# A change to a kernel

A Trainium2 kernel in Tile. Each change is traced through the code before it is run; then its result is given, and at the end why.

## The inputs

From the reference program:

~~~python
D_MODEL = 1024
BATCH = 1
SEQ = 512
DEPTH = 1
DEC_BATCH = 1
DEC_SEQ = 32
PAST_LEN = 128
CHUNK = 64
PLE_DIM = 256
M_HEADS = 4
M_INNER = 2 * D_MODEL
M_HD = M_INNER // M_HEADS
CONV_W = 4
H_EXPAND = 128
H_WIDTH = D_MODEL
H_HEADS = H_WIDTH // H_EXPAND
IN_SIZES = (M_INNER, M_INNER, M_INNER, M_HEADS, M_HEADS, H_WIDTH, H_WIDTH, H_WIDTH, H_WIDTH, D_MODEL, D_MODEL)
N_IN = 3 * M_INNER + 2 * M_HEADS + 4 * H_WIDTH + 2 * D_MODEL
EPS = 1e-6
kernel_name = 'mlstm_hgrn2_gated_stream_step'
_drawn_inputs = setup_inputs
def setup_inputs(seed: int = 0) -> dict:
    key = jax.random.key(seed)
    ks = jax.random.split(key, 32)
    nrm = lambda k, s, sc: jax.random.normal(k, s, jnp.float32) * sc
    return {
        'x_prompt': nrm(ks[0], (BATCH, SEQ, D_MODEL), 1.0),
        'x_sample': nrm(ks[1], (DEC_BATCH, DEC_SEQ, D_MODEL), 1.0),
        'state_conv': nrm(ks[2], (DEPTH, DEC_BATCH, CONV_W - 1, M_INNER), 1.0),
        'state_mlstm_C': nrm(ks[3], (DEPTH, DEC_BATCH, M_HEADS, M_HD, M_HD), 0.05),
        'state_mlstm_n': nrm(ks[4], (DEPTH, DEC_BATCH, M_HEADS, M_HD), 0.05),
        'state_mlstm_m': nrm(ks[5], (DEPTH, DEC_BATCH, M_HEADS), 1.0),
        'state_hgrn': nrm(ks[6], (DEPTH, DEC_BATCH, H_HEADS, H_EXPAND, H_EXPAND), 0.1),
        'p_prompt': nrm(ks[7], (DEPTH, BATCH, SEQ, PLE_DIM), 1.0),
        'p_sample': nrm(ks[8], (DEPTH, DEC_BATCH, DEC_SEQ, PLE_DIM), 1.0),
        'norm_g': 1.0 + nrm(ks[9], (DEPTH, D_MODEL), 0.1),
        'w_in': nrm(ks[10], (DEPTH, D_MODEL, N_IN), D_MODEL ** -0.5),
        'b_ig': nrm(ks[11], (DEPTH, M_HEADS), 0.1),
        'b_fg': jnp.linspace(3.0, 6.0, M_HEADS)[None, :] + nrm(ks[12], (DEPTH, M_HEADS), 0.1),
        'conv_w': nrm(ks[13], (DEPTH, CONV_W, M_INNER), CONV_W ** -0.5),
        'conv_b': nrm(ks[14], (DEPTH, M_INNER), 0.02),
        'w_qm': nrm(ks[15], (DEPTH, M_HEADS, M_HD, M_HD), M_HD ** -0.5),
        'w_km': nrm(ks[16], (DEPTH, M_HEADS, M_HD, M_HD), M_HD ** -0.5),
        'mnorm_g': 1.0 + nrm(ks[17], (DEPTH, M_INNER), 0.1),
        'm_skip': 1.0 + nrm(ks[18], (DEPTH, M_INNER), 0.1),
        'w_brm': nrm(ks[19], (DEPTH, M_INNER, D_MODEL), M_INNER ** -0.5),
        'hgrn_lb': nrm(ks[20], (DEPTH + 1, H_WIDTH), 0.1),
        'hnorm_g': 1.0 + nrm(ks[21], (DEPTH, H_WIDTH), 0.1),
        'w_brh': nrm(ks[22], (DEPTH, H_WIDTH, D_MODEL), H_WIDTH ** -0.5),
        'w_out': nrm(ks[23], (DEPTH, D_MODEL, D_MODEL), D_MODEL ** -0.5),
        'w_ple': nrm(ks[24], (DEPTH, PLE_DIM, D_MODEL), PLE_DIM ** -0.5),
        'w_pg': nrm(ks[25], (DEPTH, D_MODEL, D_MODEL), D_MODEL ** -0.5),
        'final_g': 1.0 + nrm(ks[26], (D_MODEL,), 0.1),
    }
def setup_inputs(seed=0):
    import zlib
    import numpy as np
    out = dict(_drawn_inputs(seed))
    spreads = {}
    factors = {'state_hgrn': 8.0, 'm_skip': 3.442}
    for name, (base, spread) in spreads.items():
        noise = np.random.default_rng([zlib.crc32(name.encode()), seed]).standard_normal(out[name].shape)
        drawn = base * np.exp(spread * noise) if base else spread * noise
        out[name] = __import__('jax').numpy.asarray(drawn.astype(out[name].dtype))
    for name, factor in factors.items():
        out[name] = (out[name] * factor).astype(out[name].dtype)
    return out
~~~

## The kernel

This version passes the check below. Parts that the changes do not touch are left out, as marked.

~~~python
from contextlib import ExitStack, nullcontext
import numpy as np
import concourse.bass as bass
import concourse.tile as tile
from concourse import mybir
from concourse._compat import with_exitstack
F32 = mybir.dt.float32
F32R = mybir.dt.float32r
I32 = mybir.dt.int32
U8 = mybir.dt.uint8
AF = mybir.ActivationFunctionType
ALU = mybir.AluOpType
P = 128
D = 1024
KD = D // P
NS = 32
NP = 512
T = NS + NP
# ... lines 19 to 21 left out
KH = HD // P
HH = 8
NB = NP // P
VW = HD + 4
VH = VW // 2
EPS = 1e-6
NEG = -1e30
# ... lines 29 to 38 stand in the diff
NPIECE = 5
AHEAD = 3
SCRATCH = 1024
RAWAHEAD = 4
WQ = 256
BRCONV = 2
EARLY = 8
# ... lines 46 to 52 stand in the diff
V_FG, V_CW, V_CB, V_MG, V_SK, V_LB, V_HG, V_CS, V_GV = 0, 8, 72, 88, 104, 120, 136, 144, 192
NV = 195
@with_exitstack
def hybrid_step(ctx: ExitStack, tc: tile.TileContext, a, o):
    nc = tc.nc
    V, S, G, PE = nc.vector, nc.scalar, nc.gpsimd, nc.tensor
    cp = ctx.enter_context(tc.tile_pool(name="cp", bufs=1))
    wp = ctx.enter_context(tc.tile_pool(name="wp", bufs=NPIECE))
    xp = ctx.enter_context(tc.tile_pool(name="xp", bufs=KD // 2))
    sp = ctx.enter_context(tc.tile_pool(name="sp", bufs=NSLOT))
    tp = ctx.enter_context(tc.tile_pool(name="tp", bufs=2))
    pa = ctx.enter_context(tc.tile_pool(name="pa", bufs=2, space=bass.MemoryType.PSUM))
    dr = ctx.enter_context(tc.tile_pool(name="dr", bufs=1, space=bass.MemoryType.DRAM))
    pd = ctx.enter_context(tc.tile_pool(name="pd", bufs=4, space=bass.MemoryType.PSUM))
    def slot(name, dt=F32):
# ... lines 68 to 73 stand in the diff
        return ap.rearrange("p (a b) -> p a b", a=2)
    def phalves(name):
        return [pd.tile([P, 512], F32, tag="h", name=f"{name}{b}") for b in range(2)]
    def half(b):
        return slice(b * TH, (b + 1) * TH)
    def paux(name):
        return pa.tile([P, 2, 512], F32, tag="a", name=name)
    def split(src, name):
        hi, lo = slot(name + "h", F32R), slot(name + "l", F32R)
        S.copy(hi[:, :T], src)
        V.tensor_tensor(lo[:, :T], src, hi[:, :T].bitcast(F32), ALU.subtract)
        return hi, lo
    def pair_tile(name, ring):
        t = xp.tile([P, 2 * T], F32R, tag=f"x{ring}", name=name)
        return t[:, :T], t[:, T:]
    def psplit(src, name, ring):
        hi, lo = pair_tile(name, ring)
        S.copy(hi, src)
        V.tensor_tensor(lo, src, hi.bitcast(F32), ALU.subtract)
        return hi, lo
    def raw_piece(src, name):
        raw = wp.tile([P, WP], F32, tag="wr", name=name, bufs=NRAW)
        nc.sync.dma_start(raw[:, : src.shape[-1]], src)
        return raw
    made = {}
    def split_piece(raw, name, cols=WP, chunk=WP, eng=V):
        hi = wp.tile([P, WP], F32R, tag="wh", name=name + "h")
        lo = wp.tile([P, WP], F32R, tag="wl", name=name + "l")
        for c in range(0, cols, chunk):
            c = slice(c, min(c + chunk, cols))
# ... lines 104 to 112 left out
    def dense(w, off, step, m, xs, name):
        both = phalves(name)
        n = len(xs)
        for k, (xh, xl) in enumerate(xs):
            for j, (x, xx) in enumerate(((0, xh), (0, xl), (1, xh))):
                for b in range(2):
                    PE.matmul(
                        both[b][:m, :TH],
                        part(w, off + k * step, m, x),
# ... lines 122 to 125 left out
        return [t[:m, :TH] for t in both]
    def rsqrt(y, v, p, n, iters=3):
        t = small("rsq_t", [P, 8], I32)
        u = small("rsq_u", [P, 8])
        V.tensor_scalar(t[:p, :n], v.bitcast(I32), 1, None, ALU.logical_shift_right)
        V.tensor_scalar(y.bitcast(I32), t[:p, :n], -1, 0x5F3759DF, ALU.mult, ALU.add)
        for _ in range(iters):
# ... lines 133 to 135 left out
    vec = cp.tile([P, NV], F32, name="vec")
    def pick(out, op, base, chan, step, keep, fill):
        G.memset(out, keep)
        G.affine_select(
            out=out, in_=out, compare_op=op, fill=fill, base=base, pattern=[[step, P]], channel_multiplier=chan
# ... lines 141 to 148 stand in the diff
    for k in range(KD - 2):
        load(k)
        if k == 3:
            nc.sync.dma_start(vec, a["vec"])
    gv = vec[:MH, V_GV : V_GV + 3]
    ident = cp.tile([P, P], F32, name="ident")
    pick(ident, ALU.not_equal, 0, 1, -1, 0.0, 1.0)
    ones = cp.tile([P, 2], F32, name="ones")
    G.memset(ones, 1.0)
    zero4 = cp.tile([P, 4], F32, name="zero4")
    G.memset(zero4, 0.0)
    one4 = cp.tile([P, 4], F32, name="one4")
    G.memset(one4, 0.0)
    G.memset(one4[:, 0:1], 1.0)
    def vcol(i):
        return vec[:, i : i + 1]
    def rms_cols(acc, blocks, name, pc=None):
        pc = pc or paux(name + "pc")
        n = len(blocks)
        st = small("rms_s", [P, 8])
        V.memset(st[:, :n], 1.0)
        for i, (t0, m) in enumerate(blocks):
            PE.matmul(pc[:m, 0, 2 * i : 2 * i + 2], acc[:, t0 : t0 + m], ones, start=True, stop=True)
# ... lines 172 to 194 left out
    def conv_in(ft, acc, raw):
        ub = conv_tile(ft)
        for b, places in enumerate(conv_parts(ub)):
            for d, c in places:
                if raw:
                    V.tensor_tensor(d, acc[b][:, c], rb[:, b * TH + c.start : b * TH + c.stop], ALU.mult)
                else:
                    S.copy(d, acc[b][:, c])
        return ub
    def conv_scale(ub):
        for d, c in ((slice(3, 35), slice(0, NS)), (slice(38, 550), slice(NS, T))):
# ... lines 206 to 209 left out
    def steps(both, w, ks, off=0, step=P, m=P):
        for k in ks:
            for j, (x, xx) in enumerate(((0, x0[k][0]), (0, x0[k][1]), (1, x0[k][0]))):
                for b in range(2):
                    PE.matmul(
                        both[b][:m, :TH],
                        part(w, off + k * step, m, x),
# ... lines 217 to 220 left out
    uo = cp.tile([P, 16, 2, 3], F32, name="uo")
    ya_d = dr.tile([KD, P, T], F32, name="ya_d")
    ya = []
    st8 = [dict(ub=[], cc=[], cs=[], vt=[], z=[]) for _ in range(MH)]
    cmask = cp.tile([P, P], F32, name="cmask")
    pick(cmask, ALU.is_ge, 0, -1, 1, 0.0, NEG)
    anti = cp.tile([P, P], F32, name="anti")
    pick(anti, ALU.not_equal, 1 - P, 1, 1, 0.0, 1.0)
    cmask3 = cp.tile([3 * NS, NS], F32, name="cmask3")
    vone = cp.tile([3 * NS, 4], F32, name="vone")
    for i in range(3):
# ... lines 232 to 240 stand in the diff
    one, other = half(0), half(1)
    def xf_sums(k):
        ring = f"x{int(k in (1, 2))}"
        h = xp.tile([P, 4, TH], F32R, tag=ring, name=f"xfh{k}")
        l = xp.tile([P, 4, TH], F32R, tag=ring, name=f"xfl{k}")
        u = cp.tile([P, T], F32, tag="lm", name=f"xu{k}")
        x11, x12 = u[:, one], u[:, other]
        x21, x22 = (tp.tile([P, TH], F32, tag="half", name=f"xv{k}{b}", bufs=3) for b in range(2))
        (h1, l1), (h2, l2) = ([t.bitcast(F32) for t in xs[i]] for i in (k, k + KD // 2))
        V.tensor_tensor(u, h1, l1, ALU.add)
        for b, t in enumerate((x21, x22)):
# ... lines 252 to 256 left out
        S.copy(h[:, :2], two(u))
        V.tensor_tensor(l[:, :2], two(u), h[:, :2].bitcast(F32), ALU.subtract)
        S.copy(h[:, 2], x21)
        V.tensor_tensor(l[:, 2], x21, h[:, 2].bitcast(F32), ALU.subtract)
        S.mul(h[:, 3], x22, -1.0)
# ... lines 262 to 264 left out
    class One:
        def __init__(self, key, unit, cut, then):
            self.key, self.unit, self.cut, self.then = key, unit, cut, then
            self.ps = None
        def raws(self):
            return [(self.unit, 0), (self.unit, 1)]
        def blocks(self, times):
            return [
                (
                    times[i],
                    [(self.unit, i // 2)] if i % 2 == 0 else [],
                    self.prepare(i // 2) if i % 2 == 0 else None,
                    self.run(i),
                    [self.key] if i == 3 else [],
                )
                for i in range(4)
            ]
        def prepare(self, i):
            def make(raw):
                if i == 0:
                    self.w = []
                self.w.append(split_piece(raw[self.unit, i], f"wi{self.unit}{i}"))
            return make
        def run(self, i):
            def go():
                if i == 0:
                    self.ps = phalves(f"d{self.unit}")
                halves = (slice(0, self.cut), slice(self.cut, T))
                for k in (2 * i, 2 * i + 1):
                    xh, xl = xs[k]
                    for j, (x, xx) in enumerate(((0, xh), (0, xl), (1, xh))):
                        for b, c in enumerate(halves):
                            PE.matmul(
                                self.ps[b][:, : c.stop - c.start],
                                part(self.w, k * P, P, x),
                                xx[:, c],
                                start=(k == 0 and j == 0),
                                stop=(k == KD - 1 and j == 2),
                            )
                    if k == KD - 1:
                        self.then(self.ps)
                    yield
            return go
# ... lines 308 to 316 stand in the diff
        def blocks(self, times):
            a, b = self.unit, self.other
            k = self.keys
            return [
                (times[0], [(a, 0)], self.make("a11"), self.run("a11", 0, True, self.after1), []),
                (times[1], [(b, 0), (b, 1)], self.make("s2"), self.run("s2", 0, False, self.after6), []),
                (times[2], [(a, 1)], self.make("a12"), self.run("a12", 1, True, self.after2), []),
                (times[3], [], self.make("s3"), self.run("s3", 0, False, self.after7), []),
                (times[4], [], self.make("s1"), self.run("s1", 1, True, self.after5), []),
                (times[5], [], self.make("a22"), self.run("a22", 0, False, self.after4), [k[1]]),
                (times[6], [], self.make("s4"), self.run("s4", 1, False, self.after3), [k[0]]),
            ]
        def make(self, form):
            def go(raw):
                a, b = self.unit, self.other
                q = self.sums
                def add(name, x, y):
                    q[name] = wp.tile([P, WP], F32, tag="wu", name=f"w{name}{a}", bufs=NSUM)
# ... lines 335 to 378 left out
        def put(self, i, b, ps, t, how):
            with tc.high_priority():
                for d, c in self.tiles[i][1][b]:
                    if how == "add":
                        V.tensor_tensor(d, ps[:, c], t[:, c], ALU.add)
                    elif how == "minus":
                        V.scalar_tensor_tensor(d, ps[:, c], -1.0, t[:, c], ALU.mult, ALU.subtract)
                    else:
                        S.mul(d, ps[:, c], -1.0)
# ... lines 388 to 391 left out
        def after7(self, ps):
            self.keep("t167", ps)
            if self.late is not None:
                self.put(1, 1, self.late, self.t["t167"], "minus")
        def after2(self, ps):
            self.put(0, 0, ps, self.t["t1"], "add")
        def after5(self, ps):
            if "t167" in self.t:
                self.put(1, 1, ps, self.t["t167"], "minus")
            else:
                self.late = ps
        def after4(self, ps):
            self.put(1, 0, ps, None, "flip")
            self.thens[1](self.tiles[1][0])
        def after3(self, ps):
            self.put(0, 1, ps, self.t["t16"], "add")
            self.thens[0](self.tiles[0][0])
    def pair(what, f, unit, dest, then):
# ... lines 410 to 429 stand in the diff
            self.order = [b for *_, b in sorted(order, key=lambda x: x[:3])]
            for i, b in enumerate(self.order):
                for key in b[4]:
                    self.when[key] = 2 * (i + 1)
            self.loads = [r for b in self.order for r in b[1]]
            self.raw, self.loaded, self.made = {}, 0, 0
            self.rest = self.steps()
        def prepare(self, upto):
            while self.made < min(upto, len(self.order)):
# ... lines 439 to 444 left out
                if b[2]:
                    with tc.issue_after(self.behind.ins) if self.behind is not None else nullcontext():
                        b[2](self.raw)
                self.made += 1
        def steps(self):
            for i, b in enumerate(self.order):
                self.prepare(i + 1 + AHEAD)
                yield from b[3]()
        def to(self, n):
            while self.done < n:
                next(self.rest, None)
                self.done += 1
        def run(self, chain):
            for n in chain:
                self.to(self.done + n)
# ... lines 460 to 487 left out
    def fill(h):
        def value(f, t):
            st8[h]["vt"][f] = t
# ... lines 491 to 525 left out
        S.activation(fg, fg, AF.Identity, bias=gv[:, 1:2])
# ... lines 527 to 529 left out
        S.activation(e, e, AF.Ln, bias=1.0)
# ... lines 531 to 554 left out
        S.activation(em, em, AF.Exp, scale=-1.0)
# ... lines 556 to 589 left out
    def stage_decay(h):
        bc = tp.tile([P, T + NS], F32, tag="bc", name=f"bc{h}")
        nc.sync.dma_start(bc, nm_d[h : h + 1, :].to_broadcast([P, T + NS]))
        d01 = [slot(f"dm{h}0"), slot(f"dm{h}1")]
        d2 = slot(f"dm{h}2")
# ... lines 595 to 599 left out
        for j in range(NB):
            for i in range(j, NB):
                d = dj[j][:, (i - j) * P : (i - j + 1) * P]
                src = d if i == j else bc[:, NS + i * P : NS + (i + 1) * P]
                S.activation(d, src, AF.Exp, bias=col[:, combo[(j, i)], h : h + 1])
        decayed = S.activation(ds, ds, AF.Exp, bias=cols[:, 0, h : h + 1])
        wi = cp.tile([P, NS], F32, name=f"wi{h}")
        G.tensor_copy(wi, bc[:, T : T + NS])
        st8[h].update(dj=dj, ds=ds, wi=wi, decayed=decayed)
    def triple(src, name, after=None):
        t = small(name, [P, KH, 3, NS], bufs=1)
        for f in range(KH):
            with tc.issue_after(after.ins) if after is not None else nullcontext():
                last = G.tensor_copy(t[:, f], src[f][:, :NS].rearrange("p (o t) -> p o t", o=1).to_broadcast([P, 3, NS]))
        return t.rearrange("p f o t -> p f (o t)"), last
    def stage_k(h):
        cs = st8[h]["cs"]
        kf, ks = [], []
        for u in range(2):
# ... lines 619 to 625 stand in the diff
                    first = read
                kf.append(t)
                kh, kl = slot(f"kh{h}{u}{f}", F32R), slot(f"kl{h}{u}{f}", F32R)
                S.copy(kh[:, :NP], t[:, NS:T])
                V.tensor_tensor(kl[:, :NP], t[:, NS:T], kh[:, :NP].bitcast(F32), ALU.subtract)
                ks.append((kh, kl))
        ksm, copied = triple(kf, "ksm")
        st8[h].update(kf=kf, ks=ks, ksm=ksm, copied=copied)
        return first
    def stage_q(h, u):
        t = st8[h]
        if u == 0:
            t.update(qs=[], qf=small("qf", [P, KH * NS]), qw=small("qw", [P, KH, 2, NS], F32R))
        w = t.pop("wq", None) or weight(a["w_qm"][h, u], f"wq{h}{u}")
# ... lines 640 to 646 stand in the diff
                    read = S.copy(qh[:, half(b)], acc[b])
                    low = V.tensor_tensor(ql[:, half(b)], acc[b], qh[:, half(b)].bitcast(F32), ALU.subtract)
            t["qs"].append((qh, ql))
        if u:
            with tc.issue_after(read.ins):
                S.activation(small("silu", [1, 2]), ident[:1, :2], AF.Silu)
        return low
    def stage_scores(h):
        dj, ds, wi, ks, ksm, qs, qf, qw = (st8[h][k] for k in ("dj", "ds", "wi", "ks", "ksm", "qs", "qf", "qw"))
        for i in range(KH):
            qt = small("qt", [P, NS])
            G.tensor_tensor(qt, qf[:, i * NS : (i + 1) * NS], wi, ALU.mult)
            G.tensor_copy(qw[:, i, 0], qt)
            G.tensor_tensor(qw[:, i, 1], qt, qw[:, i, 0].bitcast(F32), ALU.subtract)
        sh2, sl2 = slot(f"sh2{h}", F32R), slot(f"sl2{h}", F32R)
        st = []
        for j in range(NB):
            pn = paux(f"sc{h}{j}")
            n = NP - j * P
            for f in range(KH):
                for i, (x, y) in enumerate(((0, 0), (0, 1), (1, 0))):
                    PE.matmul(
                        pn[:, 0, :n],
# ... lines 670 to 674 left out
            with tc.high_priority():
                V.tensor_tensor(dj[j], pn[:, 0, :n], dj[j], ALU.mult)
# ... lines 677 to 684 left out
        pn = paux(f"scs{h}")
# ... lines 686 to 699 left out
    def memory(h, f, kw, vv, pool=paux):
        pn = pool(f"C{h}{f}")
        pn = pn if isinstance(pn, list) else [pn[:, 0], pn[:, 1]]
# ... lines 703 to 719 left out
        yield
    kv_d = dr.tile([2 * NB, 2, P, VW], F32, name="kv_d")
    def mchain(h, pump):
        t = st8[h]
        kf, ksm, wi = t["kf"], t["ksm"], t["wi"]
        kw = []
        for b in range(NB):
            yield 4 if h else 1
            pt = paux(f"kt{h}{b}")
            for f in range(KH):
                PE.transpose(pt[:, 0, f * P : (f + 1) * P], kf[f][:, NS + b * P : NS + (b + 1) * P], ident)
            kh, kl = slot(f"kwh{h}{b}", F32R), slot(f"kwl{h}{b}", F32R)
            wc = col[:, 10 + b, h : h + 1]
            with tc.high_priority():
                S.mul(kh[:, :HD], pt[:, 0, :], wc)
                V.scalar_tensor_tensor(kl[:, :HD], pt[:, 0, :], wc, kh[:, :HD].bitcast(F32), ALU.mult, ALU.subtract)
            kw.append((kh, kl))
        yield 4 if h else 1
        pt = paux(f"kts{h}")
        for f in range(KH):
            PE.transpose(pt[: 3 * NS, 0, f * P : (f + 1) * P], ksm[:, f], ident)
        kws = small("kws", [3 * NS, HD], F32R, bufs=1)
        wc = cols[:, 1, h : h + 1]
        with tc.high_priority():
            S.mul(kws, pt[: 3 * NS, 0, :], wc)
            lo = slice(2 * NS, 3 * NS)
            V.scalar_tensor_tensor(kws[lo], pt[lo, 0, :], wc[lo], kws[lo].bitcast(F32), ALU.mult, ALU.subtract)
        c0 = [eslot(f"c0{h}{f}") for f in range(KH)]
# ... lines 748 to 755 stand in the diff
            return ch, cl
        if h:
            yield max(0, max(pump.when["v", f] for f in range(KH)) - pump.done)
        vt = t["vt"]
        vv = []
        for b in range(NB):
            yield 1
            pt = paux(f"vt{h}{b}")
            for f in range(KH):
                PE.transpose(pt[:, 0, f * P : (f + 1) * P], vt[f][:, NS + b * P : NS + (b + 1) * P], ident)
            vh, vl = slot(f"vh{h}{b}", F32R), slot(f"vl{h}{b}", F32R)
            with tc.high_priority():
                S.copy(vh[:, :HD], pt[:, 0, :])
                V.tensor_tensor(vl[:, :HD], pt[:, 0, :], vh[:, :HD].bitcast(F32), ALU.subtract)
            G.tensor_copy(vh[:, HD:VW], one4)
            G.tensor_copy(vl[:, HD:VW], zero4)
            vv.append((vh, vl))
        yield 1
        pt = paux(f"vts{h}")
# ... lines 775 to 777 left out
        vs = small("vs", [3 * NS, VW], F32R, bufs=1)
        with tc.high_priority():
            S.copy(vs[:, :HD], pt[: 3 * NS, 0, :])
        G.tensor_copy(vs[:, HD:VW], vone)
        lo = slice(NS, 2 * NS)
        with tc.high_priority():
            low = V.tensor_tensor(vs[lo, :HD], pt[lo, 0, :], vs[lo, :HD].bitcast(F32), ALU.subtract)
# ... lines 785 to 790 left out
        def new_memory(f, g):
            pn = pd.tile([P, 512], F32, tag="h", name=f"Cs{h}{f}{g}")
# ... lines 793 to 825 left out
        def sample():
            pn = paux(f"nm{h}{NB}")
            for f in range(KH):
                ch, cl = olds[f]
                last = f == KH - 1
# ... lines 831 to 851 left out
        for i in range(NB):
            if i == NB - 1:
                ysm = sample()
            pn = paux(f"nm{h}{i}")
# ... lines 856 to 893 left out
        hs = []
# ... lines 895 to 910 left out
    def stage_br(h):
        hs = st8[h]["hs"]
        for u in range(4):
            w = weight(a["w_brm"][h, u], f"wbm{h}{u}")
            for f in range(2):
                y = eslot(f"y{h}{u}{f}")[:, :T]
                if h:
                    nc.sync.dma_start(y, ya_d[u * 2 + f])
                acc = dense(w, f * P, 256, P, hs, f"ya{h}{u}{f}")
                for b in range(2):
                    if h == 0:
                        S.copy(y[:, half(b)], acc[b])
# ... lines 923 to 929 left out
    lb, lc = cp.tile([P, HH], F32, name="lb"), cp.tile([P, HH], F32, name="lc")
    def hgrn_bounds(decayed):
        l0, l1 = vec[:, V_LB : V_LB + HH], vec[:, V_LB + HH : V_LB + 2 * HH]
        lm, le = small("lbm", [P, HH]), small("lbe", [P, 2, HH])
# ... lines 934 to 938 left out
        def rest():
            V.tensor_tensor(lm, le[:, 0, :], le[:, 1, :], ALU.add)
            V.reciprocal(lm, lm)
            V.tensor_tensor(lb, le[:, 0, :], lm, ALU.mult)
            V.tensor_tensor(lc, le[:, 1, :], lm, ALU.mult)
        return rest
# ... lines 945 to 950 stand in the diff
                sxt.rearrange("p (o t) -> p o t", o=1).to_broadcast([P, 2, P]),
                float(c),
# ... lines 953 to 959 stand in the diff
        V.memset(warm, 0.0)
        wps = paux("warm")
        for _ in range(WARM):
            PE.matmul(wps[:, 0, :P], warm, warm, start=True, stop=True)
        acc = [phalves("u0"), phalves("u1")]
        pc = paux("r0pc")
        u2 = paux("u2")
        acc.append([u2[:, 0], u2[:, 1]])
# ... lines 968 to 970 left out
        for k in range(KD):
            t = xt[k]
            hi, lo = pair_tile(f"x0{k}", k // (KD // 2))
            g = t[:, T : T + 1]
            S.mul(hi, t[:, :T], g)
            V.scalar_tensor_tensor(lo, t[:, :T], g, hi.bitcast(F32), ALU.mult, ALU.subtract)
            x0.append((hi, lo))
            wf[k].append(split_piece(wf[k][0], f"wf{k}", NF * P))
# ... lines 979 to 981 left out
            sqk = slot(f"r0q{k}")[:, :T]
            if k not in (0, 2):
                S.activation(sqk, t[:, :T], AF.Square)
            else:
                G.tensor_tensor(sqk, t[:, :T], t[:, :T], ALU.mult)
            sq.append(sqk)
# ... lines 988 to 1062 left out
        def silu():
            f = len(cc)
            cc.append(conv_silu(f, cv[f]))
            hi, lo = slot(f"cs{f}h", F32R), slot(f"cs{f}l", F32R)
            S.copy(hi[:, :T], cc[f][:, :T])
            cs.append((hi, lo))
        def silu_low(f):
            hi, lo = cs[f]
# ... lines 1071 to 1086 left out
        for _ in range(GATED):
            next(gates)
    with tc.manual_schedule(engines={mybir.EngineType.PE}):
        for h in range(MH):
            if h:
                stage_decay(h)
            else:
                values_out()
                st8[0].update(vt=vt, cc=cc, cs=cs)
                pump = Pump(fill(0))
                pump.to(EARLY)
            stage_k(h)
            if h == 0:
                st8[0]["wq"] = weight(a["w_qm"][0, 0], "wq00")
                with tc.issue_after(made["wq001"][0].ins), tc.issue_after(made["wk011"][1].ins):
                    *_, (nm_d, *rows) = gates
# ... lines 1103 to 1108 left out
            if h == 0:
                pump.behind = low
            else:
                pump = Pump(fill(h))
                pump.to(2)
# ... lines 1114 to 1119 left out
            pump.run(mchain(h, pump))
            pump.end()
            if h < MH - 1:
                last = stage_br(h)
            if h == 0:
                with tc.issue_after(last.ins):
                    lmask = level_masks()
    nc.scalar.dma_start(o["u"], uo)
# ... lines 1128 to 1161 stand in the diff
            )
        def value(h, t):
            hs[h]["ii"] = t
        def gate(h, t):
            S.activation(t[:, :T], t[:, :T], AF.Silu)
            hs[h]["gg"] = t
        def merge_a(f, t):
            S.activation(t[:, :T], t[:, :T], AF.Sigmoid)
            y = slot(f"ya{f}")[:, :T]
            nc.sync.dma_start(y, ya_d[f])
            V.tensor_tensor(y, y, t[:, :T], ALU.mult)
            yas[f] = y
        def merge_b(f, t):
# ... lines 1175 to 1197 stand in the diff
        for li, c in enumerate(LEVELS):
            smp = c < NS
            n = HB if smp else NA
            km = tp.tile([P, NA], F32, tag="vs", name=f"km{h}{c}", bufs=1)
            S.copy(
# ... lines 1203 to 1209 stand in the diff
                    pn[:, 0, b * P : (b + 1) * P],
                    km[:, b * P : (b + 1) * P],
                    view(qq, b * P, ((2 * c, P // (2 * c)), (HB + c, 2), (1, c))),
                    start=True,
                    stop=True,
                )
# ... lines 1216 to 1255 stand in the diff
            G.tensor_tensor(
                aa[:, j],
                at[:, :NA].rearrange("p (b t) -> p b t", b=2),
                tri[:, j : j + 1, :].to_broadcast([P, 2, P]),
# ... lines 1260 to 1265 stand in the diff
        G.memset(kit, 0.0)
# ... lines 1267 to 1280 stand in the diff
            PE.matmul(pu[:, 0, c], kt[:, c], it[:, c], start=True, stop=True)
        PE.matmul(pu[:, 1, :P], kts, its, start=True, stop=True)
        sb = tf
        S.copy(sb[:, :P], pu[:, 0, :P])
        for b, ti in ((1, 0), (2, 2), (3, 3)):
            V.scalar_tensor_tensor(
                sb[:, b * P : (b + 1) * P],
                sb[:, (b - 1) * P : b * P],
                told[:, ti : ti + 1],
                pu[:, 0, b * P : (b + 1) * P],
                ALU.mult,
                ALU.add,
            )
        nc.sync.dma_start(o["Sp"][h], sb[:, (NB - 1) * P : NP])
# ... lines 1295 to 1301 stand in the diff
            PE.matmul(po[:, 0, d], aa[:, j, i, :], it[:, d], start=True, stop=(b == 0))
            if b:
# ... lines 1304 to 1316 stand in the diff
        for b in range(NB):
            S.activation(osq, ov[:, b * P : (b + 1) * P], AF.Square, accum_out=hv[:, b : b + 1])
# ... lines 1319 to 1332 stand in the diff
        for b, (_, _, j) in enumerate(chunks):
            PE.transpose(pt[:, 0, b * P : (b + 1) * P], ov[:, b * P : (b + 1) * P], ident if j else anti)
        PE.transpose(pt[:, 1, :P], osb, anti)
        g = vcol(V_HG + h)
        ob = slot(f"ob{h}")
        V.scalar_tensor_tensor(ob[:, NS:T], pt[:, 0, :], g, gg[:, NS:T], ALU.mult, ALU.mult)
        V.scalar_tensor_tensor(ob[:, :NS], pt[:, 1, P - NS : P], g, gg[:, :NS], ALU.mult, ALU.mult)
        obf.append(ob)
        hs[h].clear()
# ... lines 1342 to 1353 stand in the diff
    for k in range(2):
        t = slot(f"p{k}")
        nc.sync.dma_start(t[:, :T], a["pT"][k])
        ps_.append(split(t[:, :T], f"ps{k}"))
    def ple_units(n):
# ... lines 1359 to 1365 stand in the diff
    obs = [psplit(t[:, :T], f"os{h}", h // (KD // 2)) for h, t in enumerate(obf)]
    ple_units(2)
    ys = xs
    for f in range(KD):
        w = weight(a["w_brh"][f], f"wbh{f}")
        acc = dense(w, 0, P, P, obs, f"yb{f}")
# ... lines 1372 to 1376 left out
        S.copy(yh, t[:, :T])
# ... lines 1378 to 1380 left out
    for f in range(KD):
        t = slot(f"h1{f}")
        nc.sync.dma_start(t[:, :T], a["xT"][f, :, :T])
        w = weight(a["w_out"][f], f"wo{f}")
        acc = dense(w, 0, P, P, ys, f"o{f}")
        for b in range(2):
            V.tensor_tensor(t[:, half(b)], acc[b], t[:, half(b)], ALU.add)
        h1.append(t)
        h1s.append(psplit(t[:, :T], f"h1{f}", f // (KD // 2)))
# ... lines 1390 to 1392 left out
    def pg_unit(b, f):
        c = slice(b * TH, (b + 1) * TH)
# ... lines 1395 to 1425 left out
    with tc.manual_schedule(engines={mybir.EngineType.PE}):
# ... lines 1427 to 1438 left out
        rest = memories()
        for _ in range(TAIL[0]):
            next(rest)
        r = rms_cols(squares[1], blocks, "r11")
        for _ in range(TAIL[1]):
            next(rest)
        norm_out(1, norm_bcast(1, r))
        for _ in rest:
# ... lines 1447 to 1454 left out
def kernel(**inputs):
# ... lines 1456 to 1496 left out
    outs = {
# ... lines 1498 to 1525 left out
~~~

## The check

Each version is built for the chip and then run in the instruction-level simulator with its race detector on. The run must end, and the outputs must be finite and agree with the reference within bounds. A version can fail by a data race, a semaphore race, a deadlock, NaN or inf, wrong values, a read of memory that it has not written, or a refusal by the build. The simulator fills memory that was never written with NaN and refuses most reads of bytes that still belong to an earlier tile. Tile gives a tile its slot at its first write; tiles of one tag take their slots in the order in which the code first writes them, while other ready work may be reordered; a deadlock over slots is found when the kernel is built.

## Change 1, to the kernel above

~~~diff
--- before.py
+++ after.py
@@ -29,10 +29,10 @@
 HB = NP // 2 + NS
 LEVELS = (1, 2, 4, 8, 16, 32, 64)
 GAP = 20
-STEPS = (2, 3, 3, 3, 3, 3, 3)
+STEPS = (4, 4, 4, 4, 4, 4, 4)
 SLOT = 550
 NSLOT = 26
-NEVAC = 12
+NEVAC = 8
 WP = 512
 NRAW = 8
 NSUM = 4
@@ -46,7 +46,7 @@
 WARM = 8
 U3AT = 1
 GATED = 2
-LASTBR = 2
+TAILS = {0: 1, 1: 1, 2: 1, 4: 1}
 WSPLIT = 256
 U5, U7, U4, U6 = range(4)
 TAIL = (5, 4)
@@ -68,6 +68,8 @@
         return sp.tile([P, SLOT], dt, tag="s", name=name)
     def eslot(name, dt=F32):
         return sp.tile([P, SLOT], dt, tag="e", name=name, bufs=NEVAC)
+    def epair(name, dt=F32):
+        return sp.tile([P, 2, SLOT], dt, tag="ee", name=name, bufs=2)
     def small(name, shape, dt=F32, bufs=2, tag=None):
         return tp.tile(shape, dt, tag=tag or name, name=name, bufs=bufs)
     def two(ap):
@@ -141,8 +143,11 @@
         )
     NF = 3
     xt, wf = [], []
+    early = []
     def load(k):
-        t = eslot(f"x{k}")
+        if k % 2 == 0 and k < 4:
+            early.append(epair(f"x{k}"))
+        t = early[k // 2][:, k % 2] if k < 4 else eslot(f"x{k}")
         nc.sync.dma_start(t[:, : T + 1], a["xT"][k])
         xt.append(t)
         wf.append([raw_piece(a["w_first"][k], f"wf{k}r")])
@@ -232,9 +237,10 @@
         G.tensor_copy(cmask3[i * NS : (i + 1) * NS], cmask[:NS, :NS])
         G.tensor_copy(vone[i * NS : (i + 1) * NS], (one4, zero4, one4)[i][:NS])
     tri = cp.tile([P, 2, P], F32, name="tri")
-    pick(tri[:, 0, :], ALU.is_gt, 0, 1, -1, 1.0, 0.0)
+    pick(tri[:, 0, :], ALU.is_ge, 0, 1, -1, 1.0, 0.0)
     pick(tri[:, 1, :], ALU.is_gt, 0, -1, 1, 1.0, 0.0)
     sxt = cp.tile([P, P], F32, name="sxt")
+    dmask = cp.tile([P, HB], U8, name="dmask")
     def masks():
         t = cp.tile([P, T], F32, tag="lm", name="lmask")
         return t[:, :T].bitcast(U8)[:, : len(LEVELS) * HB].rearrange("p (l t) -> p l t", l=len(LEVELS))
@@ -308,9 +314,9 @@
     def plain(t):
         return t, tuple(((t[:, b * TH : (b + 1) * TH], slice(0, TH)),) for b in range(2))
     class Two:
-        def __init__(self, outs, woven=False):
+        def __init__(self, outs, solo=False):
             self.keys, (self.unit, self.other), self.dests, self.thens = zip(*outs)
-            self.sums, self.w, self.t, self.late, self.woven = {}, {}, {}, None, woven
+            self.sums, self.w, self.t, self.late, self.solo = {}, {}, {}, None, solo
         def raws(self):
             a, b = self.unit, self.other
             return [(a, 0), (b, 0), (b, 1), (a, 1)]
@@ -410,20 +416,19 @@
         return Two(
             [((what, f + i), unit + i, lambda f=f + i: dest(f), lambda t, f=f + i: then(f, t)) for i in range(2)]
         )
-    ALONE, HEAD, NEXT, WOVEN, WITHIN = (0, 1, 2, 3), (0, 3, 1, 6, 5, 9, 11), (0, 3, 5, 6, 8, 9, 11), (0, 3, 1, 7, 5, 9, 10), (2, 4, 6, 8)
+    ALONE, HEAD, NEXT = (0, 1, 2, 3), (0, 3, 1, 6, 5, 9, 11), (0, 3, 5, 6, 8, 9, 11)
     class Pump:
         def __init__(self, todo):
             self.done, self.when, self.behind = 0, {}, None
             order, base = [], 0
             for n, e in enumerate(todo):
                 last = todo[n - 1] if n else None
-                woven = isinstance(last, Two) and last.woven
                 if isinstance(e, One):
-                    times, length = (WITHIN, 11) if woven else (ALONE, 4)
-                elif e.woven:
-                    times, length = WOVEN, 0
+                    times, length = ALONE, 4
+                elif e.solo:
+                    times, length = HEAD, 12
                 else:
-                    times, length = NEXT if isinstance(last, Two) else HEAD, 7
+                    times, length = NEXT if isinstance(last, Two) and not last.solo else HEAD, 7
                 for i, b in enumerate(e.blocks(times)):
                     order.append((base + b[0], n, i, b))
                 base += length
@@ -619,7 +624,12 @@
             w = st8[h].pop("wk", None) or weight(a["w_km"][h, u], f"wk{h}{u}", eng=V if h else G)
             for f in range(2):
                 acc = dense(w, f * P, 256, P, cs, f"k{h}{u}{f}")
-                t = eslot(f"kf{h}{u}{f}")
+                if h:
+                    t = eslot(f"kf{h}{u}{f}")
+                else:
+                    if f == 0:
+                        both = epair(f"kf{h}{u}")
+                    t = both[:, f]
                 for b in range(2):
                     read = S.mul(t[:, half(b)], acc[b], HD**-0.5)
                 if u == 0:
@@ -640,7 +650,13 @@
         for f in range(2):
             acc = dense(w, f * P, 256, P, t["cs"], f"q{h}{u}{f}")
             i = u * 2 + f
-            qh, ql = [eslot(f"q{n}{h}{i}", F32R) for n in "hl"] if h else pair_tile(f"q{i}", 1)
+            if h == 0:
+                qh, ql = pair_tile(f"q{i}", 1)
+            elif i < 2:
+                qhl = epair(f"q{h}{i}", F32R)
+                qh, ql = qhl[:, 0], qhl[:, 1]
+            else:
+                qh, ql = [eslot(f"q{n}{h}{i}", F32R) for n in "hl"]
             S.copy(t["qf"][:, i * NS : (i + 1) * NS], acc[0][:, :NS])
             for b in range(2):
                 with tc.high_priority():
@@ -748,8 +764,11 @@
         for f in range(KH):
             nc.sync.dma_start(c0[f][:, :VW], a["C0"][h, f])
         def old(f):
-            new = eslot if f < 2 else slot
-            ch, cl = new(f"c0h{h}{f}", F32R), new(f"c0l{h}{f}", F32R)
+            if f < 2:
+                chl = epair(f"c0p{h}{f}", F32R)
+                ch, cl = chl[:, 0], chl[:, 1]
+            else:
+                ch, cl = slot(f"c0h{h}{f}", F32R), slot(f"c0l{h}{f}", F32R)
             with tc.high_priority():
                 S.copy(ch[:, :VW], c0[f][:, :VW])
                 V.tensor_tensor(cl[:, :VW], c0[f][:, :VW], ch[:, :VW].bitcast(F32), ALU.subtract)
@@ -945,6 +964,16 @@
     def level_masks():
         lmask = masks()
         nc.sync.dma_start(sxt, a["sxt"])
+        G.memset(dmask, 0.0)
+        V.tensor_scalar(
+            dmask[:, : 2 * P].rearrange("p (b t) -> p b t", b=2),
+            sxt.rearrange("p (o t) -> p o t", o=1).to_broadcast([P, 2, P]),
+            0.0,
+            None,
+            ALU.is_equal,
+        )
+        V.tensor_scalar(dmask[:NS, 2 * P :], sxt[:NS, :NS], 0.0, None, ALU.is_equal)
+        G.memset(lmask[:, :, 2 * P :], 0.0)
         for i, c in enumerate(LEVELS):
             V.tensor_scalar(
                 lmask[:, i, : 2 * P].rearrange("p (b t) -> p b t", b=2),
@@ -953,7 +982,7 @@
                 None,
                 ALU.is_ge,
             )
-            V.tensor_scalar(lmask[:, i, 2 * P :], sxt[:, :NS], float(c), None, ALU.is_ge)
+            V.tensor_scalar(lmask[:NS, i, 2 * P :], sxt[:NS, :NS], float(c), None, ALU.is_ge)
         return lmask
     with tc.manual_schedule(engines={mybir.EngineType.Activation, mybir.EngineType.DVE, mybir.EngineType.PE}):
         warm = small("warm", [P, P], bufs=1, tag="vsm")
@@ -1128,34 +1157,29 @@
     NA = NP // 2
     def unrev(t):
         return t[:, HB - 1 :: -1]
-    def view(t, off, dims):
-        base = t[:, 0:T]
+    def view(t, off, dims, n=T):
+        base = t[:, 0:n]
         return bass.AP(base.tensor, base.offset + off, [list(base.ap[0])] + [list(d) for d in dims])
     chunks = ((slice(P, 2 * P), 1, 0), (slice(0, P), 0, 0), (slice(HB, HB + P), 0, 1), (slice(HB + P, T), 1, 1))
     csmp, wide = slice(NA, HB), slice(NA, NA + P)
     hs = [dict() for _ in range(HH)]
     gbs, yas = [None] * KD, [None] * KD
     def units():
-        def forget(h, acc):
+        def forget(h, t):
             lbc, lcc = lb[:, h : h + 1], lc[:, h : h + 1]
-            tf, kk = eslot(f"tf{h}"), eslot(f"hk{h}")
-            S.activation(unrev(tf), acc[0][:, :HB], AF.Sigmoid)
-            S.activation(tf[:, HB:T], acc[1][:, :NA], AF.Sigmoid)
-            S.activation(unrev(kk), acc[0][:, :HB], AF.Sigmoid, scale=-1.0)
-            S.activation(kk[:, HB:T], acc[1][:, :NA], AF.Sigmoid, scale=-1.0)
-            S.activation(tf[:, :T], tf[:, :T], AF.Identity, scale=lcc, bias=lbc)
+            kq = epair(f"hkq{h}")
+            kk = kq[:, 0]
+            S.activation(kk[:, :T], t[:, :T], AF.Sigmoid, scale=-1.0)
             S.mul(kk[:, :T], kk[:, :T], lcc)
-            hs[h].update(tf=tf, kk=kk)
-        def query(h, acc):
-            tf, kk = hs[h]["tf"], hs[h]["kk"]
-            q0, qq, kq = eslot(f"q0{h}"), slot(f"hq{h}"), slot(f"kq{h}")
-            S.activation(unrev(q0), acc[0][:, :HB], AF.Silu)
-            S.activation(q0[:, HB:T], acc[1][:, :NA], AF.Silu)
-            V.tensor_tensor(qq[:, :T], q0[:, :T], tf[:, :T], ALU.mult)
-            V.tensor_tensor(kq[:, :T], q0[:, :T], kk[:, :T], ALU.mult)
-            hs[h].update(q0=q0, qq=qq, kq=kq)
-        def value_tile(h):
-            t = eslot(f"hi{h}")
+            S.activation(t[:, :T], t[:, :T], AF.Sigmoid)
+            S.activation(t[:, :T], t[:, :T], AF.Identity, scale=lcc, bias=lbc)
+            hs[h].update(tf=t, kk=kk, kq=kq)
+        def query(h, t):
+            qq = hs[h]["kq"][:, 1]
+            S.activation(t[:, :T], t[:, :T], AF.Silu)
+            V.tensor_tensor(qq[:, :T], t[:, :T], hs[h]["tf"][:, :T], ALU.mult)
+            hs[h].update(q0=t, qq=qq)
+        def turned(t):
             return t, (
                 ((t[:, HB - 1 : HB - 1 - TH : -1], slice(0, TH)),),
                 ((t[:, HB - 1 - TH :: -1], slice(0, HB - TH)), (t[:, HB:T], slice(HB - TH, TH))),
@@ -1175,23 +1199,29 @@
             S.activation(t[:, :T], t[:, :T], AF.Sigmoid)
             gbs[f] = t
         for h in range(HH):
-            yield One(("f", h), 56 + h, HB, lambda acc, h=h: forget(h, acc))
-            yield One(("q", h), 48 + h, HB, lambda acc, h=h: query(h, acc))
+            yield Two(
+                [
+                    (("q", h), 48 + h, lambda h=h: turned(slot(f"hq{h}")), lambda t, h=h: query(h, t)),
+                    (("f", h), 56 + h, lambda h=h: turned(eslot(f"tf{h}")), lambda t, h=h: forget(h, t)),
+                ],
+                h == 0,
+            )
             yield Two(
                 [
                     (("g", h), 72 + h, lambda h=h: plain(eslot(f"hg{h}")), lambda t, h=h: gate(h, t)),
-                    (("i", h), 64 + h, lambda h=h: value_tile(h), lambda t, h=h: value(h, t)),
-                ],
-                h < HH - 1,
+                    (("i", h), 64 + h, lambda h=h: turned(eslot(f"hi{h}")), lambda t, h=h: value(h, t)),
+                ]
             )
         for f in range(0, KD, 2):
             yield pair("ga", f, 80 + f, lambda f: plain(eslot(f"ga{f}")), merge_a)
             yield pair("gb", f, 88 + f, lambda f: plain(eslot(f"gb{f}")), merge_b)
+    diag = small("diag", [P, 2, P], bufs=1, tag="ksm")
+    G.memset(diag, 0.0)
     def chain(h):
-        tf, kk, q0, qq, kq, ii = (hs[h][k] for k in ("tf", "kk", "q0", "qq", "kq", "ii"))
+        tf, kk, q0, qq, kq = (hs[h][k] for k in ("tf", "kk", "q0", "qq", "kq"))
+        rest = tail(h - 1) if h else None
         at = tp.tile([P, NA + P], F32, tag="bc", name=f"at{h}")
         G.memset(at, 0.0)
-        dg = small("dg", [P, 5])
         told = tf[:, :T]
         ttmp, base = q0, 0
         tsmp = None
@@ -1203,7 +1233,19 @@
                 km.rearrange("p (n j c) -> p n j c", j=2, c=c),
                 view(kk, HB, ((2 * c, NA // (2 * c)), (c - HB, 2), (1, c))),
             )
-            yield STEPS[li]
+            if li == 0:
+                yield 2
+                pn = paux(f"pd{h}")
+                for j in range(2):
+                    for b in range(2):
+                        x = slice(j * HB + b * P, j * HB + (b + 1) * P)
+                        PE.matmul(pn[:, j, b * P : (b + 1) * P], kk[:, x], q0[:, x], start=True, stop=True)
+                PE.matmul(pn[:, 0, NA:HB], kk[:, wide], q0[:, csmp], start=True, stop=True)
+                V.copy_predicated(at[:, :HB], dmask, pn[:, 0, :HB])
+                V.copy_predicated(diag.rearrange("p b t -> p (b t)"), dmask[:, :NA], pn[:, 1, :NA])
+                yield STEPS[li] - 2
+            else:
+                yield STEPS[li]
             pn = paux(f"pl{h}{c}")
             for b in range(2):
                 PE.matmul(
@@ -1216,40 +1258,29 @@
             if smp:
                 PE.matmul(pn[:, 0, NA:HB], kk[:, wide], qq[:, csmp], start=True, stop=True)
             nb, na = n // (2 * c), NA // (2 * c)
-            tb = told[:, : 2 * nb].rearrange("p (n t) -> p n t", t=2)
-            ta = told[:, told.shape[-1] - 2 * na :].rearrange("p (n t) -> p n t", t=2)
             tn = ttmp[:, base : base + nb + na]
-            sides = ((tb, 0, nb, 1, 0), (ta, HB, na, 0, nb))
-            for x, far in ((kk, True), (qq, False)):
-                for t, lo, m, first, _ in sides:
-                    i = first if far else 1 - first
-                    xv = x[:, lo : lo + 2 * c * m].rearrange("p (n t c) -> p n t c", t=2, c=c)
-                    V.tensor_tensor(
-                        xv[:, :, i, :], xv[:, :, i, :], t[:, :, 1 - i : 2 - i].to_broadcast([P, m, c]), ALU.mult
-                    )
-            if told.shape[-1] == 2 * (nb + na):
+            old = told.shape[-1]
+            sides = ((0, nb, 1, 0, 0), (HB, na, 0, old - 2 * na, nb))
+            for lo, m, first, to, _ in sides:
+                x = view(kq.rearrange("p x t -> p (x t)"), lo + first * c, ((SLOT + (c if first == 0 else -c), 2), (2 * c, m), (1, c)))
+                t = view(told, to + 1 - first, ((1 if first else -1, 2), (2, m), (0, c)), old)
+                V.tensor_tensor(x, x, t, ALU.mult)
+            if old == 2 * (nb + na):
                 t = told.rearrange("p (n t) -> p n t", t=2)
                 V.tensor_tensor(tn, t[:, :, 0], t[:, :, 1], ALU.mult)
             else:
-                for t, _, m, _, o_ in sides:
+                for _, m, _, to, o_ in sides:
+                    t = told[:, to : to + 2 * m].rearrange("p (n t) -> p n t", t=2)
                     V.tensor_tensor(tn[:, o_ : o_ + m], t[:, :, 0], t[:, :, 1], ALU.mult)
-            V.copy_predicated(at[:, :NA], lmask[:, li, :NA], pn[:, 0, :NA])
-            if smp:
-                V.copy_predicated(at[:NS, NA:HB], lmask[:NS, li, NA:HB], pn[:NS, 0, NA:HB])
+            V.copy_predicated(at[:, :n], lmask[:, li, :n], pn[:, 0, :n])
             base += nb + na
             if c == NS // 2:
                 tsmp = tn[:, nb - 1 : nb]
             told = tn
-            if li == 0:
-                yield 1
-                pn = paux(f"pd{h}")
-                for b, (c_, _, _) in enumerate(chunks):
-                    PE.matmul(pn[:, 0, 2 * b : 2 * b + 2], kq[:, c_], ones, start=True, stop=True)
-                PE.matmul(pn[:, 0, 2 * NB : 2 * NB + 2], kq[:, wide], ones, start=True, stop=True)
-                V.tensor_copy(dg[:, :NB], pn[:, 0, 0 : 2 * NB : 2])
-                V.tensor_copy(dg[:NS, NB : NB + 1], pn[:NS, 0, 2 * NB : 2 * NB + 1])
-            if li == 2 and h:
-                yield 1
+            if rest is not None and li in TAILS:
+                for _ in range(TAILS[li]):
+                    next(rest)
+            if li == len(LEVELS) - 1 and h:
                 finish(h - 1)
         aa = tp.tile([P, 2, 2, P], F32, tag="kws", name=f"aa{h}", bufs=1)
         for j in range(2):
@@ -1260,6 +1291,10 @@
                 ALU.mult,
             )
         G.tensor_tensor(at[:NS, NA:HB], at[:NS, NA:HB], tri[:NS, 0, :NS], ALU.mult)
+        G.tensor_tensor(aa[:, 1], aa[:, 1], diag, ALU.add)
+        hs[h].update(at=at, aa=aa, told=told, tsmp=tsmp)
+    def tail(h):
+        tf, kk, qq, ii, at, aa, told, tsmp = (hs[h][k] for k in ("tf", "kk", "qq", "ii", "at", "aa", "told", "tsmp"))
         kt, it = kk[:, :NP], ii[:, :NP]
         kit = small("kit", [P, 2, P], tag="qw")
         kts, its = kit[:, 0], kit[:, 1]
@@ -1267,14 +1302,13 @@
         s0 = small("s0", [P, P], tag="qf")
         nc.sync.dma_start(s0, a["S0"][h])
         for n, src, dst, dss in ((0, ii, it, its), (1, kk, kt, kts)):
-            yield n
             pt = paux(f"ht{h}")
             for b, (c, _, _) in enumerate(chunks):
                 PE.transpose(pt[:, 0, b * P : (b + 1) * P], src[:, c], ident)
             PE.transpose(pt[:NS, 1, :P], src[:, csmp], ident)
             S.copy(dst, pt[:, 0, :])
             S.copy(dss[:NS], pt[:NS, 1, :P])
-        yield 3
+            yield 1
         pu = paux(f"su{h}")
         for b in range(NB):
             c = slice(b * P, (b + 1) * P)
@@ -1295,7 +1329,7 @@
         sn = small("sn", [P, P], bufs=1)
         V.scalar_tensor_tensor(sn, s0, tsmp, pu[:, 1, :P], ALU.mult, ALU.add)
         nc.sync.dma_start(o["Ss"][h], sn)
-        yield 2
+        yield 1
         po = paux(f"ho{h}")
         for b, (c, i, j) in enumerate(chunks):
             d = slice(b * P, (b + 1) * P)
@@ -1304,13 +1338,11 @@
                 PE.matmul(po[:, 0, d], qq[:, c], sb[:, (b - 1) * P : b * P], start=False, stop=True)
         PE.matmul(po[:, 1, :P], at[:, wide], its, start=True, stop=False)
         PE.matmul(po[:, 1, :P], qq[:, wide], s0, start=False, stop=True)
-        ov = kq
+        ov = slot(f"ov{h}")
         osb = small("osb", [P, P])
         G.memset(osb, 0.0)
-        for b in range(NB):
-            d = slice(b * P, (b + 1) * P)
-            V.scalar_tensor_tensor(ov[:, d], it[:, d], dg[:, b : b + 1], po[:, 0, d], ALU.mult, ALU.add)
-        V.scalar_tensor_tensor(osb[:NS], its[:NS], dg[:NS, 4:5], po[:NS, 1, :P], ALU.mult, ALU.add)
+        S.copy(ov[:, :NP], po[:, 0, :])
+        S.copy(osb[:NS], po[:NS, 1, :P])
         hv, hr = small("hv", [P, 5]), small("hr", [P, 5])
         V.memset(hv, 1.0)
         osq = small("osq", [P, P], bufs=1, tag="vsm")
@@ -1319,14 +1351,11 @@
         S.activation(osq[:NS], osb[:NS], AF.Square, accum_out=hv[:NS, NB : NB + 1])
         V.tensor_scalar(hv, hv, 1.0 / P, EPS, ALU.mult, ALU.add)
         rsqrt(hr, hv, P, 5)
-        V.tensor_tensor(
-            ov[:, :NP].rearrange("p (b e) -> p b e", b=NB),
-            ov[:, :NP].rearrange("p (b e) -> p b e", b=NB),
-            hr[:, :NB].rearrange("p (b o) -> p b o", o=1).to_broadcast([P, NB, P]),
-            ALU.mult,
-        )
-        V.tensor_scalar(osb[:NS], osb[:NS], hr[:NS, NB : NB + 1], None, ALU.mult)
+        for b in range(NB):
+            S.mul(ov[:, b * P : (b + 1) * P], ov[:, b * P : (b + 1) * P], hr[:, b : b + 1])
+        S.mul(osb[:NS], osb[:NS], hr[:NS, NB : NB + 1])
         hs[h].update(ov=ov, osb=osb)
+        yield 1
     def finish(h):
         ov, osb, gg = (hs[h][k] for k in ("ov", "osb", "gg"))
         pt = paux(f"hoT{h}")
@@ -1342,12 +1371,13 @@
     obf = []
     with tc.manual_schedule(engines={mybir.EngineType.PE}):
         pump = Pump(list(units()))
-        pump.to(8 * LASTBR)
+        pump.to(14)
         stage_br(MH - 1)
         for h in range(HH):
-            pump.to(pump.when["i", h])
+            pump.to(pump.when["q", h])
             pump.run(chain(h))
-        pump.to(pump.done + 16)
+        for i, _ in enumerate(tail(HH - 1)):
+            pump.to(pump.done + (2, 2, 4, 12)[i])
         finish(HH - 1)
         pump.end()
     ps_, ple = [], []
@@ -1359,7 +1389,7 @@
         for f in range(len(ple), len(ple) + n):
             w = weight(a["w_ple"][f], f"wple{f}", cols=2 * P)
             acc = dense(w, 0, P, P, ps_, f"ple{f}")
-            t = eslot(f"pleo{f}")
+            t = slot(f"pleo{f}")
             for b in range(2):
                 S.copy(t[:, half(b)], acc[b])
             ple.append(t)
~~~

### Trace

1. Hunks in order, without judgement.
 - Constants: `STEPS` becomes seven 4s, `NEVAC` goes 12 to 8, and `TAILS` replaces `LASTBR`.
 - `epair` adds tag `ee`: two tiles [P, 2, 550].
 - `load`: x0..x3 go to two `epair`s, x4..x7 stay in `e`.
 - `tri[:, 0]` becomes `is_ge`; a new `dmask` [P, 288] U8 is added.
 - `Two`/`Pump`: `woven` is replaced by `solo`.
 - `stage_k`, `stage_q`, `old`: some `e` tiles move to `ee`.
 - `level_masks`: fills `dmask`, zeroes the sample columns of `lmask`, writes only `:NS` there.
 - `units`: f and q become one `Two`; kk and qq share the pair `hkq`.
 - `chain`: diagonal by matmul, merged level multiplies, one predicated copy. `diag` takes tag `ksm`.
 - `tail(h)` is split off and run inside `chain(h+1)`. `ov` takes an `s` slot.
 - `pleo` moves from `e` to `s`.

2. Space. 12×550 fp32 becomes 8×550 + 2×1100, an equal amount. `dmask` adds 288 bytes and `dg` goes. `diag` (1024 B) fits the `ksm` slot (4·3·32·4 = 1536 B). Growth is small.

3. Do the earlier phases fit `e`=8, `ee`=2? x takes 2 pairs and 4 `e`. kf of head 0 takes 2 pairs after the x reads. The `c0p0` pairs follow the `kt` transposes and `triple`, which are the last printed readers of kf. For h≥1, kf takes 4 `e`, q takes 2 pairs plus 4 `e`: exactly 8 and 2. The old count was 4+8=12, also exact, so the replacement is one for one. Then 4 `c0` reuse the kf slots and 2 `c0p` reuse the q pairs; the old demand was 8 of 12, now 4 of 8 plus 2 of 2. Closed, apart from `eslot` uses in lines left out.

4. Order within the new `Two`. `query` reads `hs[h]["tf"]` and `["kq"]`; who sets them? Keys are (q, f). `after4` calls `thens[1]` (f) at offset 9 and `after3` calls `thens[0]` (q) at offset 11, in both HEAD and NEXT. `forget` therefore runs first. `turned` covers 287..16, 15..0 and 288..543, which is all 544 columns. Closed.

5. Pump times. The solo unit occupies 0..11, seven blocks, so `pump.to(14)` finishes it before `stage_br(3)`. g/i 0 starts at 12 (HEAD) and qf 1 at 19 (NEXT). NEXT offsets mod 7 are 0,3,5,6,1,2,4, so the steady state has one block per time. From time 21, index = time − 8. q1 is at time 30: when = 46; f1 is 42. `chain(0)` runs 14 to 42, then `to(46)`; `chain(1)` runs 46 to 74. f2 has when = 70. i0 is at time 21, when 28, before `tail(0)` first reads `ii` in `chain(1)`. Closed.

6. Three `hkq` at once could deadlock with two slots. Is hkq(h) finished before hkq(h+2) is written? Its last read is `qq[:, wide]` in the fourth part of `tail(h)`, run at li=4 of `chain(h+1)`. For h=0 that is step 46+20 = 66. `forget(2)` is emitted by the block that ends at 70. Later heads shift by 28 on both sides (7 levels × 4 = 14 blocks). The readers precede in PE program order and no cycle forms. Closed by `TAILS` having 4 at most.

7. `e` during the heads, with B the base of qf(h): tf lives B+8 to B+36, hg B+12 to B+40, hi B+15 to B+36. At most two of each are alive, so six. Gates at the end: ga0 is first written at time 122 beside tf6, hi6, hg6, tf7, hg7, hi7, seven in all. The fourth tail part precedes time 125 and frees tf6 and hi6 before ga1. After `finish(7)`, gb0..5 plus ga6, ga7 make 8. gb6 is first written at 171, after `merge_a(6)` at 170. All eight gb then fill `e`, and `pleo` no longer asks for it. Closed.

8. `s` slots. In the heads: hq for up to two heads, one `ov` and the growing `obf`; later ob 8 + ya 8 + p 2 + `ps` splits 4 + ple 2 = 24 of 26, with ob freed as `obs` is made. After that, h1 8 + ple 8 + splits 4 = 20; the rest of the tail is left out, so a shortage there cannot be ruled out.

9. Other rings: `at` has two `bc` slots; at(h−1) ends at li=4 of chain h, before at(h+1). `aa` has one slot; aa(h−1) is read at li=4 and aa(h) is written after li=6. `paux` tiles in `chain` and `tail` are each consumed before the next yield or tail call. `tail` yields four times: `TAILS` takes four, and the last loop indexes a 4-tuple.

10. Diagonal. At li=0, before kk is scaled and before q0 is overwritten by `tn`, `pn[:, j, ...]` gets kk.T @ q0 for both sides. Each is a single start matmul, so the bank-wide clear of bits noted in the Trainium skill's PSUM page harms no open group. `dmask` puts j=0 into `at`; level masks `>= c` with c≥1 do not touch zeros of `sxt`. `tri[:,0]` (p−t ≥ 0) keeps that diagonal; `tri[:,1]` (strict) removes it and `diag` supplies j=1. The block index of `aa[:, 1]` is i, as in `chunks`. The host making of `sxt` is left out; its use as levels fits zeros on the diagonal alone. Old `dg` and `kq` terms are all removed, so nothing is counted twice.

11. Is the wider predicated copy clean? `at[:, :288]` now takes all partitions in the sample columns. PSUM there is fully written, since `kk[:, wide]` has 128 columns. The mask is zero below `NS` by `G.memset(lmask[:, :, 2 * P :], 0.0)` and `G.memset(dmask, 0.0)`, so rows 32..127 stay 0. `diag` is wholly memset first, and its diagonals are rewritten each head.

12. Merged multiply. For first=1: x starts at lo+c in kk, the second row at +550−c, which is lo in qq; t starts at `to`, then `to+1`. For first=0: x is lo, then qq at lo+c; t is `to+1`, then `to`. Both match the old indices `i` and `1-i`. c=1: nb=144, na=128, old=544. c=16: 9+8=17. c=32: nb=na=4, old=17, `to` = 17−8 = 9, the old `ta`. Sum of `tn`: 272+136+68+34+17+8+4 = 539 ≤ 544. Three free dims lie within the "three 3-D patterns" the Trainium skill gives for this layout on the scalar-operands page, counting the partition separately. Steps stay inside the 1100-element row, and dim 0 alone carries the partitions.

13. `tail` arithmetic: `sb = tf` is written after tf was last used at li=0; told and tsmp live in hq(h) until the third part. `ov[:, :NP]` and `osb` are written before Square and the scaling. `S.mul` with a [P,1] scale is legal on ScalarE, and its PSUM reads are legal too.

14. Weighing: no fault is found. The riskiest new accesses are the two-slot `hkq` ring and the paired in-place view; the first closes at steps 66 against 70, the second by the index match in step 12. The remaining doubt is the `s` count in the left-out tail, where `pleo` adds eight. The forecast is a pass.

Verdict before the run: it passes the check (chance of passing: 76 in 100).

### Result

The version passed the check.

## Why change 1 passed

A near version deadlocked:

~~~text
DeadlockException: Deadlock detected!
Tile yb00_13903 (needed by I-13905, InstMatmult from kernel.py::121) is waiting for a slot of tag 'h' of pool 'pd' (bufs=4); all of that tag's slots are held by ple00_13851, ple01_13852, ple10_13874, ple11_13875.
Tile pleo0_13865 (needed by I-13866, InstTensorCopy from kernel.py::1394) is waiting for a slot of tag 'e' of pool 'sp' (bufs=8); all of that tag's slots are held by gb0_12589, gb1_12590, gb2_13044, gb3_13045, gb4_13347, gb5_13348, gb6_13635, gb7_13636.
[cut]
~~~

From that version to this one:

~~~diff
--- before.py
+++ after.py
@@ -1390,5 +1390,5 @@
             w = weight(a["w_ple"][f], f"wple{f}", cols=2 * P)
             acc = dense(w, 0, P, P, ps_, f"ple{f}")
-            t = eslot(f"pleo{f}")
+            t = slot(f"pleo{f}")
             for b in range(2):
                 S.copy(t[:, half(b)], acc[b])
~~~

The tightest place is tag `e`, cut to `NEVAC = 8`. At the end of the units, gb0 to gb7 hold all eight slots. `ple_units(2)` is called before the `yb` loop, so its results must be stored while the gates are still held. The passing line `t = slot(f"pleo{f}")` takes tag `s`, where the printed demand is ob 8, ya 8, p 2, splits 4 and ple 2: 24 of 26.

The near version wrote `t = eslot(f"pleo{f}")`. Its message shows `pleo0` waiting for tag `e` (bufs=8), with all slots held by gb0 to gb7. Without `pleo`, the copies `S.copy(t[:, half(b)], acc[b])` cannot empty the PSUM halves, so ple00, ple01, ple10 and ple11 hold all four slots of tag `h`. `yb00` then waits for `h`. The gates are likely released only after the `yb` results, in lines left out; the message is cut before that.

The rule comes from the message: a tile needing a slot waits for its holders, and a cycle of such waits is refused at build. In the original kernel the twelve `e` slots left room beside the eight gates.

On a chip. No chip run of this version is shown, and a pass in the simulator leaves that open.

The trace in hindsight. The forecast was right. Step 7 decided it: "All eight gb then fill `e`, and `pleo` no longer asks for it", and the near version's message names exactly those eight holders. 

Recounted and holding: when = 46 for q1, 70 for f2, step 66 for the fourth tail part, 539 for the `tn` columns, 24 of 26 slots.

Step 8's doubt about `s` in the left-out tail, step 3's about unseen `eslot` uses and step 10's reliance on the unseen making of `sxt` rested on lines not printed; the pass settles all three for the simulator. The trace named no second fault.

To carry over. When a change cuts a tag's buffer count, list the tiles alive at each later use of that tag, including a stage issued before the holders are read, and move any extra request to a tag whose count has room.
